# Four-layer transformer forward pass with stick-breaking, sliding-window and dilated attention mixers

A Trainium2 kernel in raw Bass, and a series of changes to it. Each change is traced through the code, then its result is given.

The sync engine streams weights by DMA as units of `UW` = 1024 columns into `RAWS` = 4 raw slots, and `split` turns each unit into a high and a low part in a ring of `RING` = 8 slots that TensorE multiplies from. Token and hidden activations are kept as high and low parts too, and all products land in one PSUM tensor `ps` of eight banks, whose banks are reused from step to step. ScalarE does the exponentials and many PSUM copies, while VectorE does rotations, masked scores, normalization and reductions. Each engine runs its own unrolled stream over the stages; counted semaphores order them, and `Signal.note` fixes in advance which count stands for which step.

## The inputs

The reference program's inputs, by name, type and shape:

~~~text
x: float32 [1, 256, 1024]
p: float32 [4, 1, 256, 256]
ffn1_w_in: float32 [4, 1024, 5632]
ffn1_w_out: float32 [4, 2816, 1024]
ffn2_w_in: float32 [4, 1024, 5632]
ffn2_w_out: float32 [4, 2816, 1024]
ln_g: float32 [4, 3, 1024]
ln_b: float32 [4, 3, 1024]
sb_w_in: float32 [2, 1024, 3072]
sb_w_out: float32 [2, 1024, 1024]
swa_w_in: float32 [1, 1024, 1280]
swa_sinks: float32 [1, 16]
swa_w_out: float32 [1, 1024, 1024]
dil_w_in: float32 [1, 1024, 9216]
dil_w_out: float32 [1, 1024, 1024]
ple_w_proj: float32 [4, 256, 1024]
ple_w_gate: float32 [4, 1024, 1024]
~~~

## The kernel

This version passes the check below. Parts that the changes do not touch are left out, as marked.

~~~python
from contextlib import ExitStack
import concourse.bass as bass
from concourse import mybir
F32 = mybir.dt.float32
F32R = mybir.dt.float32r
I32 = mybir.dt.int32
AX = mybir.AxisListType
ALU = mybir.AluOpType
ACT = mybir.ActivationFunctionType
P = 128
D = 1024
S = 256
NT = S // P
DEPTH = 4
FF = 2816
PLE = 256
HD = 64
HALF = 8
PAIRS = HALF // 2
ALPHA = (2 * DEPTH) ** 0.25
EPS = 1e-5
NEG = -1e30
RING = 8
RAWS = 4
LEAD = 4
UW = 1024
BLK = 512
SUB = 256
NJ = (FF - BLK) // SUB
SW = 3 * P + 2
STEPS = 2 * PAIRS
DIL = ((128, 1), (512, 4), (2048, 16))
NG = len(DIL)
DW = 3 * P
CLS = 4
CW = S // CLS
CONST = {}
# ... lines 38 to 43 left out
CONST_W = _at
def mixer_of(l):
    return ("sb", "swa", "dil")[l % 3]
class Signal:
    def __init__(self, sem):
        self.sem, self.place = sem, {}
    def note(self, *key):
        self.place[key] = len(self.place) + 1
    def at(self, *key):
        return self.place[key]
def steps_of(l):
# ... lines 55 to 63 left out
    return steps
def bank_of(kind, what, hh, g=0):
    if kind == "dil":
        return {"q": 6 if (hh, g) == (1, 0) else 0, "k": 2, "v": (6, 0, 2)[g]}[what]
    if kind == "swa":
        return {"q": 2 * hh, "kv": 4}[what]
    return 2 * hh
def part_bank(what, hh, part):
    if what == "q":
        return 2 + 2 * part * (hh == 0)
    return 4 + 2 * part if hh else 6 - 6 * part
def head_bank(kind, what, hh):
    return 6 if what == "kv" else 2 if (kind, hh) == ("swa", 1) else 4
# ... lines 77 to 82 left out
def build_program(nc, A, out):
    ctx = ExitStack()
    with ctx:
        def sb(name, shape, dt=F32):
            return ctx.enter_context(nc.sbuf_tensor(name, shape, dt))
# ... lines 88 to 112 left out
        place = [0]
        def part(n):
            place[0] += n
            return arena[:, place[0] - n:place[0]]
# ... lines 117 to 132 left out
        xn = arena[:, 0:NT * D].rearrange("p (t n) -> p t n", t=NT)
        sq = arena[:, NT * D:NT * D + D]
        q1t = qT[:, 2].rearrange("p c s -> p (c s)").rearrange("p (t n) -> p t n", t=NT)
        kvt = kT[:, 1:3].rearrange("p g c s -> p (g c s)")[:, 0:NT * 256].rearrange("p (t n) -> p t n", t=NT)
        def pair_buffer(of):
            v = of[:, 1:3].rearrange("p g c s -> p (g c s)")[:, 0:4 * 384]
            return v.rearrange("p (b h n) -> p b h n", b=2, h=2)
        sw = pair_buffer(qT)
        ssp = pair_buffer(kT)
        sa = pair_buffer(vv)
        sph, spl = (v.rearrange("p c t m -> p (c t m)").rearrange("p (b h n) -> p b h n", b=2, h=2) for v in (hth[:, 0:6], htl[:, 0:6]))
        ps = ctx.enter_context(nc.psum_tensor("ps", [P, 8, BLK], F32))
        def zpair(h):
            b = (4, 6)[h % 2]
            return ps[:, b:b + 2, 0:384]
        def sb_o(h):
            return ps[:, h // 2, h % 2 * S:(h % 2 + 1) * S]
        sb_oall = ps[:, 0:2, :].rearrange("p b (c t m) -> p (b c) t m", c=2, t=NT)
        vst = vv[:, 1:3].rearrange("p g t n -> p (g t) n")
        def by_class(of):
            return of.rearrange("p k t m -> p k (t m)").rearrange("p k (w r) -> p k r w", r=CLS)
        def classes(of):
            return of.rearrange("p k t m -> p k (t m)").rearrange("p k (r w) -> p k r w", r=CLS)
        def dil_o():
            return ps[:, 2:4, :].rearrange("p b (c r w) -> p (b c) r w", c=2, r=CLS)
# ... lines 158 to 165 left out
        def y_bank(i, t, c):
            kind, l = stages[i][0:2]
            if kind == "mix" and mixer_of(l) != "dil":
                return (4 if c else {"sb": 2, "swa": 0}[mixer_of(l)]) + t
            return 4 + 2 * t + c
# ... lines 171 to 177 left out
        def signal(name):
            return Signal(ctx.enter_context(nc.semaphore(name)))
        def semaphore(name):
            return ctx.enter_context(nc.semaphore(name))
        landed = [semaphore(f"landed{s}") for s in range(RAWS)]
        hi_done = semaphore("hi_done")
        lo_done = semaphore("lo_done")
        w_used = semaphore("w_used")
        x_landed = [semaphore(f"x_landed{t}") for t in range(NT)]
        i_landed = semaphore("i_landed")
        c_landed = semaphore("c_landed")
        g_landed = semaphore("g_landed")
        b_landed = semaphore("b_landed")
        p_landed = semaphore("p_landed")
        stored = [semaphore(f"stored{t}") for t in range(NT)]
# ... lines 193 to 202 left out
        xph_done = signal("xph_done")
        xpl_done = signal("xpl_done")
        ssq_done = signal("ssq_done")
        rstd_done = signal("rstd_done")
        tok_done = signal("tok_done")
        v_done = signal("v_done")
        v_second = signal("v_second")
        s_done = signal("s_done")
        e_done = signal("e_done")
        p_done = signal("p_done")
        eT_done = signal("eT_done")
        ln_done = signal("ln_done")
        sp_done = signal("sp_done")
# ... lines 216 to 219 left out
        own_act = semaphore("own_act")
        own_dve = semaphore("own_dve")
        mh_done = semaphore("mh_done")
        masks_done = semaphore("masks_done")
# ... lines 224 to 230 left out
        UNITS = u
        NST = len(stages)
# ... lines 233 to 239 left out
        for kind, l, i, u0, n in stages:
# ... lines 241 to 251 left out
            elif kind == "mix":
                at = u0
                for what, hh, g in steps_of(l):
                    if what != "attn":
# ... lines 256 to 262 left out
                                scaled.update(range(at - 4, at))
                        elif what != "v":
                            tok_done.note(what, i, hh, g)
                            th_done.note(what, i, hh, g)
                        if what in ("v", "kv"):
                            v_done.note(i, hh, g)
                            if mixer_of(l) == "dil" and g:
                                v_second.note(i, hh, g)
                        if mixer_of(l) == "dil" and what != "v":
                            t_ready.note(what, i, hh, g)
                        if (mixer_of(l), what, g) == ("dil", "v", NG - 1):
                            for s in range(STEPS):
                                acc_ready.note("z", i, hh, s), s_done.note(i, hh, s), e_done.note(i, hh, s), p_done.note(i, hh, s)
                                t_ready.note("e", i, hh, s), eT_done.note(i, hh, s)
# ... lines 277 to 314 left out
        def wait(eng, sig, *key):
            eng.wait_ge(sig.sem, sig.at(*key))
# ... lines 317 to 320 left out
        def _(sp):
            st = {"u": 0}
            def load(src, rows, cols, ncol):
                u = st["u"]
                st["u"] += 1
                if u >= RAWS:
                    sp.wait_ge(lo_done, u - RAWS + 1)
                nk = UW // ncol
                v = src.rearrange("(k p) n -> p k n", p=P)
                sp.dma_start(view(raw, u % RAWS, ncol), v[:, rows:rows + nk, cols:cols + ncol]).then_inc(landed[u % RAWS], 16)
            def ffn(l, i, win, wout):
                for col in (0, FF):
                    for k in range(0, 8, 2):
# ... lines 334 to 365 left out
            for kind, l, i, u0, n in stages:
# ... lines 367 to 371 left out
                elif kind == "mix":
                    name = mixer_of(l)
                    win, wout = A[f"{name}_w_in"][l // 3], A[f"{name}_w_out"][l // 3]
                    for what, hh, g in steps_of(l):
                        if what == "kv":
                            for k in (0, 4):
                                load(win, k, D, 256)
                        elif what != "attn":
                            col = g * 3 * D + "qkv".index(what) * D + hh * BLK
                            if name == "sb" and what != "v":
                                for part in range(2):
                                    for k in (0, 4):
                                        load(win, k, col + part * SUB, SUB)
                            else:
                                for k in range(0, 8, 2):
                                    load(win, k, col, BLK)
                    norm_load(i)
                    y = [(k, c) for k in range(0, 8, 2) for c in range(2)]
                    if name != "dil":
                        y[0:4] = sorted(y[0:4], key=lambda kc: kc[1])
                    for k, c in y[0:4] + sorted(y[4:8], key=lambda kc: kc[1]):
                        load(wout, k, c * BLK, BLK)
# ... lines 394 to 419 left out
        def _(act):
            st = {"u": 0, "own": 0}
            def own(ins):
                st["own"] += 1
                ins.then_inc(own_act, 1)
                act.wait_ge(own_act, st["own"])
            def split(n=1):
                for _ in range(n):
                    u = st["u"]
                    if u >= UNITS:
                        return
                    st["u"] += 1
                    act.wait_ge(landed[u % RAWS], 16 * (u // RAWS + 1))
                    if u >= RING:
                        act.wait_ge(w_used, u - RING + 1)
                    act.activation(wh[:, u % RING, :], raw[:, u % RAWS, :], ACT.Copy,
                                   scale=HD ** -0.5 if u in scaled else 1.0).then_inc(hi_done, 1)
            def stream_t(key, i, t):
                for c in range(2):
                    wait(act, t_ready, key, i, t, c)
                    act.activation(xh[:, 4 * c:4 * c + 4, t, :], ps[:, x_bank(i, t, c), :].rearrange("p (k m) -> p k m", m=P),
                                   ACT.Copy).then_inc(th_done.sem, 1)
            def hidden_t(i):
                act.wait_ge(t_ready.sem, t_ready.at("h", i))
# ... lines 444 to 446 left out
            def hidden_hi(i, j):
                act.wait_ge(h_done.sem, h_done.at(i, j))
                act.activation(hth[:, h_slot(j):h_slot(j) + 2].rearrange("p c t m -> p c (t m)"), hs, ACT.Copy).then_inc(th_done.sem, 1)
            def silu(i, j):
                if j:
                    act.wait_ge(gs_done.sem, gs_done.at(i, j))
                    ins = act.activation(gs, gs, ACT.Silu)
                else:
                    act.wait_ge(w_used, ends["gate", i, 0])
                    for t in range(NT):
                        ins = act.activation(sg[:, t], ps[:, t, :], ACT.Silu)
                ins.then_inc(silu_done.sem, 1)
            def to(u0, n):
                split(u0 + n - st["u"])
# ... lines 461 to 472 left out
            def boundary(kind, i):
                if kind == "ple":
                    split(1)
                    act.wait_ge(w_used, ends["gate", i])
                    sigmoid(i, 1)
                    split(1)
# ... lines 479 to 497 left out
            def dil(i, u0):
                def exps(hh, s):
                    act.wait_ge(s_done.sem, s_done.at(i, hh, s))
                    for m in range(2):
                        n = 2 * s + m
                        ins = act.activation(dsc[:, s % 3, m], dsc[:, s % 3, m], ACT.Exp, bias=nmx[:, 0, n:n + 1], scale=-1.0,
                                             accum_out=nmx[:, 1, n:n + 1])
                    ins.then_inc(e_done.sem, 1)
                def second_class(hh, g):
                    act.wait_ge(w_used, ends["v", i, hh, g])
                    pair, at = bank_of("dil", "v", hh, g), CW * (2 - g)
                    act.activation(vst[at:at + CW, 1:CLS:2, :], ps[CW:P, pair:pair + 2, :], ACT.Copy).then_inc(v_second.sem, 1)
                def evacuate(hh, s):
                    act.wait_ge(t_ready.sem, t_ready.at("e", i, hh, s))
                    act.activation(eT[:, s % 2], ps[:, 0:2, 0:DW], ACT.Copy).then_inc(eT_done.sem, 1)
                def out_half(hh):
                    act.wait_ge(acc_ready.sem, acc_ready.at("o", i, hh))
                    if hh == 0:
                        act.activation(by_class(o), dil_o(), ACT.Copy).then_inc(o_done.sem, 1)
                    else:
                        act.activation(by_class(xh[:, 4:8]), dil_o(), ACT.Copy).then_inc(th_done.sem, 1)
                for hh in range(2):
                    b = 36 * hh
                    late = None
                    for g in range(NG):
                        for what in "qk":
# ... lines 524 to 529 left out
                            if late == ("q", 0, 2):
                                wait(act, tl_done, "x", i, 1, 1)
                                act.activation(classes(hth), by_class(xh), ACT.Copy).then_inc(xph_done.sem, 1)
                    to(u0, b + 7)
                    copy_t("dil", i, *late)
                    to(u0, b + 8)
                    exps(hh, 0)
                    to(u0, b + 10)
                    exps(hh, 1)
                    to(u0, b + 14)
                    second_class(hh, 1)
                    evacuate(hh, 0)
                    exps(hh, 2)
                    to(u0, b + 16)
                    if hh == 1:
                        half0_out(i)
                    second_class(hh, 2)
                    evacuate(hh, 1)
                    for s in range(2, STEPS):
                        if s + 1 < STEPS:
                            exps(hh, s + 1)
                        evacuate(hh, s)
                        if s >= 6:
                            to(u0, b + 6 + 2 * s)
                    out_half(hh)
            def swa(i, u0):
                def exps(s):
                    act.wait_ge(s_done.sem, s_done.at(i, s))
                    for m in range(2):
                        for t in range(NT):
                            w, n = swa_keys(t, 1), 4 * s + 2 * m + t
                            ins = act.activation(ssc[:, s % 3, m, w], ssc[:, s % 3, m, w], ACT.Exp, bias=nmx[:, 0, n:n + 1], scale=-1.0,
                                                 accum_out=nmx[:, 1, n:n + 1])
                    ins.then_inc(e_done.sem, 1)
                def evacuate(s):
                    act.wait_ge(t_ready.sem, t_ready.at("e", i, s))
                    act.activation(eT[:, s % 2], ps[:, 6:8, 0:3 * P], ACT.Copy).then_inc(eT_done.sem, 1)
                def half_out(hh):
                    act.wait_ge(w_used, ends["q", i, 1, 0])
                    act.wait_ge(acc_ready.sem, acc_ready.at("o", i, hh))
                    act.activation(xh[:, 4 * hh:4 * hh + 4], swa_o(hh), ACT.Copy).then_inc(th_done.sem, 1)
                to(u0, 10)
                copy_t("swa", i, "kv", 0, 0)
                to(u0, 12)
                copy_t("swa", i, "q", 0, 0)
                to(u0, 14)
                exps(0)
                for s in range(STEPS):
                    if s + 1 < STEPS:
                        exps(s + 1)
                    evacuate(s)
                    if s == 1:
                        copy_t("swa", i, "q", 1, 0)
                    if s == 4:
                        half_out(0)
                    if 1 <= s <= 2:
                        to(u0, 14 + s)
                    if s >= 6:
                        to(u0, 11 + s)
                half_out(1)
            def half0_out(i):
                act.wait_ge(w_used, ends["y", i] - 8)
                wait(act, o_done, i)
                act.activation(xh[:, 0:4], o, ACT.Copy).then_inc(th_done.sem, 1)
            def sb(i, u0):
                def logs(hh, h):
# ... lines 596 to 602 left out
                def weights(hh, h):
                    act.wait_ge(cum_done.sem, cum_done.at(i, hh, h))
                    act.activation(sa[:, h % 2], zpair(h), ACT.Exp).then_inc(a_done.sem, 1)
                for hh in range(2):
                    b = 12 * hh
# ... lines 608 to 624 left out
                    if hh == 0:
                        act.activation(o, sb_oall, ACT.Copy).then_inc(o_done.sem, 1)
                    else:
                        act.activation(xh[:, 4:8], sb_oall, ACT.Copy).then_inc(th_done.sem, 1)
            def ple(i):
                split(2)
                wait(act, t_ready, "p", i)
                act.activation(pth[:], ps[:, 0, :].rearrange("p (c t m) -> p c t m", c=2, t=NT), ACT.Copy).then_inc(th_done.sem, 1)
                split(4)
                wait(act, acc_ready, "gate", i)
# ... lines 635 to 642 left out
            for kind, l, i, u0, n in stages:
                assert st["u"] == u0 + LEAD, (kind, st["u"], u0)
                if i == 1:
                    act.wait_ge(c_landed, 16)
                    act.wait_ge(p_landed, 16)
                    act.activation(ident_r[:], ident, ACT.Copy).then_inc(masks_done, 1)
                    act.activation(lower_r[:], const("lower"), ACT.Copy).then_inc(masks_done, 1)
                    act.activation(ones_r[:], const("ones"), ACT.Copy).then_inc(masks_done, 1)
                    act.activation(kill_r[:], const("kill").rearrange("p (b q) -> p b q", b=2), ACT.Copy).then_inc(masks_done, 1)
                if kind in ("ffn1", "ffn2"):
                    act.preload_act_table(ACT.Silu)
# ... lines 654 to 669 left out
        def _(dve):
# ... lines 671 to 704 left out
            def gate_sum(i, j):
                dve.wait_ge(w_used, ends["gate", i, j])
                dve.tensor_reduce(gs, ps[:, 0:2, :].rearrange("p c (r n) -> p c n r", r=2), AX.X, ALU.add).then_inc(gs_done.sem, 1)
            def hidden(i, j):
                dve.wait_ge(w_used, ends["up", i, j])
                if j:
                    own(dve.tensor_reduce(us, ps[:, 2:4, :].rearrange("p c (r n) -> p c n r", r=2), AX.X, ALU.add))
# ... lines 712 to 718 left out
            def to(u0, n):
                split(u0 + n - st["u"])
# ... lines 721 to 734 left out
            def y_wait(kind, i, t, c):
                if t == 0:
                    wait(dve, acc_ready, "y", i, c)
                else:
                    dve.wait_ge(w_used, ends["y", i] - (0 if c else 1 if kind == "ple" else 2))
            def residual(kind, i, t, c):
                y_wait(kind, i, t, c)
# ... lines 742 to 744 left out
            def center(i, t, ins):
# ... lines 746 to 751 left out
                dve.scalar_tensor_tensor(xn[:, t, :], x[:, t, :], nmean[:, t, :], gb[:, 0, :], ALU.add,
                                         ALU.mult).then_inc(xn_done.sem, 1)
            def scale(i, t):
                wait(dve, xn_done, i, t)
                wait(dve, rstd_done, i, t)
# ... lines 757 to 768 left out
            def boundary(kind, i):
# ... lines 770 to 785 left out
                stream_t("x", i + 1, 1)
            def rotate(dst, bank, n, cs, t):
                c = const(cs[0])[:, t * 32:(t + 1) * 32].unsqueeze(1).broadcast_to((P, 2 * n, 32))
                r = const(cs[1])[:, t * HD:(t + 1) * HD].rearrange("p (w d) -> p w d", w=2).unsqueeze(1).broadcast_to((P, n, 2, 32))
# ... lines 790 to 798 left out
            def tokens(kind, what, i, hh, g):
                dve.wait_ge(w_used, ends[what, i, hh, g])
                pair = bank_of(kind, what, hh, g)
                if what in ("q", "k", "kv"):
                    for t in range(NT):
                        if what == "kv":
                            d = kvt[:, t, :].rearrange("p (h w d) -> p h w d", h=2, w=2)
                            rotate([d[:, :, 0, :], d[:, :, 1, :]], pair + t, 2, ("ck", "rk"), t)
                        else:
                            rotate([qk[:, t, :].rearrange("p (h d) -> p h d", d=HD)], pair + t, 8,
                                   ("cq", "rq") if what == "q" else ("ck", "rk"), t)
                    dve.sem_inc(tok_done.sem, 1)
                if what == "v" and g == 0:
                    ins = dve.tensor_copy(vv[:, 0, :, :], ps[:, pair:pair + 2, :])
                    ins.then_inc(v_done.sem, 1)
                elif what == "v":
                    at = CW * (g - 1)
                    dve.tensor_copy(vst[at:at + CW, 0:CLS:2, :], ps[0:CW, pair:pair + 2, :]).then_inc(v_done.sem, 1)
                if what == "kv":
                    ins = dve.tensor_copy(vv[:, 0, :, 0:P], ps[:, pair:pair + 2, P:2 * P])
                    ins.then_inc(v_done.sem, 1)
            def dil(i, u0):
                def scores(hh, s):
                    dve.wait_ge(acc_ready.sem, acc_ready.at("z", i, hh, s))
                    if s >= 3:
                        dve.wait_ge(t_ready.sem, t_ready.at("e", i, hh, s - 3))
                    mask = const("dil")[:, s % NT * DW:(s % NT + 1) * DW]
                    for m in range(2):
                        n = 2 * s + m
                        ins = dve.tensor_tensor_reduce(dsc[:, s % 3, m], ps[:, 4 + 2 * (s % 2) + m, 0:DW], mask, -1.0, -NEG, ALU.add, ALU.min,
                                                       nmx[:, 0, n:n + 1])
                    ins.then_inc(s_done.sem, 1)
                def normalize(hh, s):
                    dve.wait_ge(e_done.sem, e_done.at(i, hh, s))
                    own(dve.reciprocal(nmx[:, 3, 2 * s:2 * s + 2], nmx[:, 1, 2 * s:2 * s + 2]))
                    for m in range(2):
                        ins = dve.tensor_scalar(dsc[:, s % 3, m], dsc[:, s % 3, m], nmx[:, 3, 2 * s + m:2 * s + m + 1], None, ALU.mult)
                    ins.then_inc(p_done.sem, 1)
                for hh in range(2):
                    b = 36 * hh
                    for g in range(NG):
                        for what in "qk":
# ... lines 841 to 843 left out
                            if (what, hh, g) == ("q", 0, 2):
                                dve.tensor_copy(classes(htl), by_class(xl)).then_inc(xpl_done.sem, 1)
                    to(u0, b + 8)
                    tokens("dil", "v", i, hh, 0)
# ... lines 848 to 851 left out
                    tokens("dil", "v", i, hh, 1)
                    normalize(hh, 0)
                    scores(hh, 2)
                    to(u0, b + 14)
                    normalize(hh, 1)
                    to(u0, b + 16)
                    tokens("dil", "v", i, hh, 2)
                    normalize(hh, 2)
                    if hh == 1:
                        half0_out(i)
                    scores(hh, 3)
                    scores(hh, 4)
                    for s in range(3, STEPS):
                        normalize(hh, s)
                        if s + 2 < STEPS:
                            scores(hh, s + 2)
                        if s >= 6:
                            to(u0, b + 6 + 2 * s)
                dve.wait_ge(th_done.sem, th_done.at("o", i, 1))
                dve.tensor_tensor(by_class(xl[:, 4:8]), dil_o(), by_class(xh[:, 4:8]).bitcast(F32), ALU.subtract).then_inc(tl_done.sem, 1)
            def swa(i, u0):
                def scores(s):
                    dve.wait_ge(acc_ready.sem, acc_ready.at("z", i, s))
                    if s >= 3:
                        dve.wait_ge(t_ready.sem, t_ready.at("e", i, s - 3))
                    dve.tensor_copy(ssc[:, s % 3, :, P:SW:2 * P + 1], nsink[:, 2 * s:2 * s + 2].unsqueeze(2).broadcast_to((P, 2, NT)))
                    for m in range(2):
                        for t in range(NT):
                            n = 4 * s + 2 * m + t
                            ins = dve.tensor_tensor_reduce(ssc[:, s % 3, m, swa_keys(t, 0)], ps[:, swa_z(s) + m, swa_tile(t)],
                                                           const("swa")[:, swa_tile(t)], -1.0, nsink[:, 2 * s + m:2 * s + m + 1],
                                                           ALU.add, ALU.min, nmx[:, 0, n:n + 1])
                    ins.then_inc(s_done.sem, 1)
                def normalize(s):
                    dve.wait_ge(e_done.sem, e_done.at(i, s))
                    own(dve.reciprocal(nmx[:, 3, 4 * s:4 * s + 4], nmx[:, 1, 4 * s:4 * s + 4]))
                    for t in range(NT):
                        p_ = ssc[:, s % 3, :, swa_keys(t, 0)]
                        ins = dve.tensor_tensor(p_, p_, nmx[:, 3, 4 * s + t:4 * s + 4:2].unsqueeze(2).broadcast_to((P, 2, (t + 1) * P)),
                                                ALU.mult)
                    ins.then_inc(p_done.sem, 1)
                def second_q(t):
                    if t == 0:
                        dve.wait_ge(acc_ready.sem, acc_ready.at("q", i))
                    else:
                        dve.wait_ge(w_used, ends["q", i, 1, 0])
                    rotate([q1t[:, t, :].rearrange("p (h d) -> p h d", d=HD)], bank_of("swa", "q", 1) + t, 8, ("cq", "rq"), t)
                def half_out(hh):
                    dve.wait_ge(th_done.sem, th_done.at("o", i, hh))
                    dve.tensor_tensor(xl[:, 4 * hh:4 * hh + 4], swa_o(hh), xh[:, 4 * hh:4 * hh + 4].bitcast(F32),
                                      ALU.subtract).then_inc(tl_done.sem, 1)
                to(u0, 8)
                tokens("swa", "kv", i, 0, 0)
                to(u0, 10)
                tokens("swa", "q", i, 0, 0)
                to(u0, 12)
                second_q(0)
                to(u0, 13)
                scores(0)
                scores(1)
                for s in range(STEPS):
                    normalize(s)
                    if s == 5:
                        half_out(0)
                    if s == 1:
                        second_q(1)
                        dve.sem_inc(tok_done.sem, 1)
                    if s + 2 < STEPS:
                        scores(s + 2)
                    if 2 <= s <= 4:
                        to(u0, 12 + s)
                    if s >= 6:
                        to(u0, 11 + s)
                half_out(1)
            def half0_out(i):
                wait(dve, th_done, "o", i, 0)
                dve.tensor_tensor(xl[:, 0:4], o, xh[:, 0:4].bitcast(F32), ALU.subtract).then_inc(tl_done.sem, 1)
            def sb(i, u0):
                def soft(hh, h):
                    dve.wait_ge(ln_done.sem, ln_done.at(i, hh, h))
                    own(dve.scalar_tensor_tensor(ssp[:, h % 2], zpair(h), 0.0, sw[:, h % 2], ALU.max, ALU.add))
                    own(dve.tensor_copy(sph[:, h % 2], ssp[:, h % 2]))
                    dve.tensor_tensor(spl[:, h % 2], ssp[:, h % 2], sph[:, h % 2].bitcast(F32), ALU.subtract).then_inc(sp_done.sem, 1)
                def summed(what, hh, part):
                    dve.wait_ge(w_used, ends[what, i, hh, 0, part])
                    bank = part_bank(what, hh, part)
                    dst = (qT if what == "q" else kT)[:, 0, 2 * part:2 * part + 2, :]
                    dve.tensor_reduce(dst, ps[:, bank:bank + 2, :].rearrange("p c (r n) -> p c n r", r=2), AX.X, ALU.add).then_inc(tok_done.sem, 1)
                to(u0, 10)
                tokens("sb", "v", i, 0, 0)
# ... lines 942 to 999 left out
        def _(pe):
# ... lines 1001 to 1015 left out
            def run(items, by_tile, y=(), before=None):
                u = st["u"]
                st["u"] += len(items)
                if by_tile:
                    for t in range(NT):
                        for n, it in enumerate(items):
                            if before:
                                before(t, n)
                            if t == 0:
                                ready(u + n)
                            ins = unit(u + n, t, *it(t))
                            if t == NT - 1:
                                ins.then_inc(w_used, 1)
                            elif n in y:
                                ins.then_inc(acc_ready.sem, 1)
                else:
                    for n, it in enumerate(items):
                        ready(u + n)
                        for t in range(NT):
                            if before:
                                before(t, n)
                            ins = unit(u + n, t, *it(t))
                        ins.then_inc(w_used, 1)
# ... lines 1039 to 1126 left out
            def head_t(kind, i, what, hh, g):
                wait(pe, tok_done, what, i, hh, g)
                pair = head_bank(kind, what, hh)
                src = kvt if what == "kv" else q1t if (kind, hh) == ("swa", 1) else qk
# ... lines 1131 to 1133 left out
            def swa(i):
                def z(s):
                    if s > 1:
                        pe.wait_ge(s_done.sem, s_done.at(i, s - (1 if s > 2 else 2)))
                    for t in range(NT):
                        for m in range(2):
                            pb = slice(HD * m, HD * (m + 1))
                            ins = pe.matmul(ps[:, swa_z(s) + m, swa_tile(t)], qT[pb, s // PAIRS, s % PAIRS, t * P:(t + 1) * P],
                                            kT[pb, 0, s // PAIRS, 0:(t + 1) * P], start=True, stop=True)
                    ins.then_inc(acc_ready.sem, 1)
                def tr(s):
                    pe.wait_ge(p_done.sem, p_done.at(i, s))
                    if s:
                        pe.wait_ge(eT_done.sem, eT_done.at(i, s - 1))
                    else:
                        pe.wait_ge(s_done.sem, s_done.at(i, 1))
                    for m in range(2):
                        for b in range(3):
                            at = b * P + (b > 0)
                            ins = pe.transpose(ps[:, 6 + m, b * P:(b + 1) * P], ssc[:, s % 3, m, at:at + P], ident)
                    ins.then_inc(t_ready.sem, 1)
                def av(s):
                    pe.wait_ge(eT_done.sem, eT_done.at(i, s))
                    hh = s // PAIRS
                    d = slice(hh * HD, (hh + 1) * HD)
                    for kb in range(2):
                        for m in range(2):
                            out_ = swa_o(hh)[HD * m:HD * (m + 1), s % PAIRS, kb:NT, :]
                            ins = pe.matmul(out_.rearrange("p t m -> p (t m)"), vv[:, 0, kb, d], eT[:, s % 2, m, 2 * kb * P:(2 + kb) * P],
                                            start=kb == 0, stop=kb == 1)
                    if s % PAIRS == PAIRS - 1:
                        ins.then_inc(acc_ready.sem, 1)
# ... lines 1166 to 1169 left out
                run(q0[2:3], False)
                pe.wait_ge(v_done.sem, v_done.at(i, 0, 0))
                head_t("swa", i, "kv", 0, 0)
                run(q0[3:4], False)
# ... lines 1174 to 1202 left out
            def dil(i):
                def z(hh, s):
                    if s >= 2:
                        pe.wait_ge(s_done.sem, s_done.at(i, hh, s - 2))
                    c, t = s // NT, s % NT
                    bank = 4 + 2 * (s % 2)
                    for g in range(NG):
                        for r in range(2):
                            own = slice((2 * t + r) * CW, (2 * t + r + 1) * CW)
                            keys = own if g else slice(0, S)
                            at = S + CW * ((g - 1) ^ r) if g else 0
                            for m in range(2):
                                pb = slice(HD * m, HD * (m + 1))
                                ins = pe.matmul(ps[r * CW:(r + 1) * CW, bank + m, at:at + keys.stop - keys.start], qT[pb, g, c, own],
                                                kT[pb, g, c, keys], start=True, stop=True)
                    ins.then_inc(acc_ready.sem, 1)
                def tr(hh, s):
                    pe.wait_ge(p_done.sem, p_done.at(i, hh, s))
                    if s:
                        pe.wait_ge(eT_done.sem, eT_done.at(i, hh, s - 1))
                    for m in range(2):
                        ins = transposes(dsc[:, s % 3, m], 3, m, s % NT)
                    ins.then_inc(t_ready.sem, 1)
                def av(hh, s):
                    pe.wait_ge(eT_done.sem, eT_done.at(i, hh, s))
                    c, t = s // NT, s % NT
                    for kb in range(2):
                        for m in range(2):
                            d = slice((2 * c + m) * HD, (2 * c + m + 1) * HD)
                            out_ = ps[HD * m:HD * (m + 1), 2 + c // 2, c % 2 * S + t * P:c % 2 * S + (t + 1) * P]
                            pe.matmul(out_, vv[:, 0, kb, d], eT[:, s % 2, m, kb * P:(kb + 1) * P], start=kb == 0, stop=kb == 1)
                    for r in range(2):
                        for m in range(2):
                            d = slice((2 * c + m) * HD, (2 * c + m + 1) * HD)
                            at = c % 2 * S + t * P + r * CW
                            out_ = ps[HD * m:HD * (m + 1), 2 + c // 2, at:at + CW]
                            ins = pe.matmul(out_, vst[:, 2 * t + r, d], eT[:, s % 2, m, S + r * CW:S + (r + 1) * CW], start=False,
                                            stop=r == 1, skip_group_check=True)
                    return ins
                y = y_items(8, xh, xl)
                for hh in range(2):
                    copied = pending = None
                    for g in range(NG):
                        for what in "qk":
# ... lines 1247 to 1250 left out
                            else:
                                if (what, hh, g) == ("k", 1, 0):
                                    pe.wait_ge(o_done.sem, o_done.at(i))
                                if g and (what, hh, g) != ("q", 1, 1):
                                    pe.wait_ge(tok_done.sem, tok_done.at(what, i, hh, g - 1))
                                run(items[0:3], False)
                                if copied:
# ... lines 1258 to 1263 left out
                    if hh == 1:
                        pe.wait_ge(tok_done.sem, tok_done.at("q", i, 1, 0))
                    run(v0[0:3], False)
                    pe.wait_ge(th_done.sem, th_done.at(*copied))
# ... lines 1268 to 1270 left out
                    z(hh, 0)
                    pe.wait_ge(tok_done.sem, tok_done.at("q", i, hh, 2))
                    pe.wait_ge(xph_done.sem, xph_done.at(i))
                    pe.wait_ge(xpl_done.sem, xpl_done.at(i))
                    run(v1[0:2], False)
                    pe.wait_ge(v_done.sem, v_done.at(i, hh, 0))
                    z(hh, 1)
                    run(v1[2:4], False)
                    z(hh, 2)
                    pe.wait_ge(tok_done.sem, tok_done.at("k", i, hh, 2))
                    run(v2[0:2], False)
                    pe.wait_ge(v_done.sem, v_done.at(i, hh, 1))
                    pe.wait_ge(v_second.sem, v_second.at(i, hh, 1))
                    tr(hh, 0)
                    run(v2[2:4], False)
                    z(hh, 3)
                    tr(hh, 1)
                    pe.wait_ge(v_done.sem, v_done.at(i, hh, 2))
                    pe.wait_ge(v_second.sem, v_second.at(i, hh, 2))
                    av(hh, 0)
                    for s in range(2, STEPS):
                        if s + 2 < STEPS:
                            z(hh, s + 2)
                        tr(hh, s)
                        av(hh, s - 1)
# ... lines 1296 to 1308 left out
                run([y[4], y[6], y[5], y[7]], True, y=(1, 3), before=closing(i))
            def sb(i):
                def z(hh, h):
                    for m in range(2):
                        pb = slice(HD * m, HD * (m + 1))
                        q, k = qT[pb, 0, h, :], kT[pb, 0, h, :]
                        pe.matmul(zpair(h)[:, m, 0:S], k[:, 0:P], q, start=True, stop=False)
                        pe.matmul(zpair(h)[:, m, S:S + P], k[:, P:S], q[:, P:S], start=False, stop=False)
                    for m in range(2):
                        ins = pe.matmul(zpair(h)[:, m, :].rearrange("p (b q) -> p b q", q=P)[:, 0:3:2, :], ident_r[:], kill_r[:],
                                        start=False, stop=True)
                    ins.then_inc(acc_ready.sem, 1)
                def cum(hh, h):
                    pe.wait_ge(sp_done.sem, sp_done.at(i, hh, h))
                    for m in range(2):
                        for of in (sph, spl):
                            pe.matmul(zpair(h)[:, m, :], lower_r[:], of[:, h % 2, m, :], start=False, stop=False, skip_group_check=True)
                    for m in range(2):
                        for of in (sph, spl):
                            ins = pe.matmul(zpair(h)[:, m, P:2 * P], ones_r[:], of[:, h % 2, m, 2 * P:3 * P], start=False,
                                            stop=of is spl, skip_group_check=True)
                    ins.then_inc(cum_done.sem, 1)
                def av(hh, h):
                    pe.wait_ge(a_done.sem, a_done.at(i, hh, h))
                    for m in range(2):
                        a = sa[:, h % 2, m, :]
                        c = slice((2 * h + m) * HD, (2 * h + m + 1) * HD)
                        out_ = sb_o(h)[HD * m:HD * (m + 1), :]
                        pe.matmul(out_, vv[:, 0, 0, c], a[:, 0:S], start=True, stop=False)
                        ins = pe.matmul(out_[:, P:S], vv[:, 0, 1, c], a[:, S:S + P], start=False, stop=True)
                    return ins
                y = y_items(8, xh, xl, banks=lambda t, c: y_bank(i, t, c))
                for hh in range(2):
                    v = col_items(bank_of("sb", "v", hh), BLK)
                    if hh == 0:
                        run(v, True, before=opening(i, 2))
                        for what, part in (("q", 0), ("q", 1), ("k", 0)):
                            by_column(0, part_bank(what, 0, part))
                            by_column(1, part_bank(what, 0, part))
                        pe.wait_ge(v_done.sem, v_done.at(i, 0, 0))
                        by_column(0, part_bank("k", 0, 1))
                    else:
                        for part in range(2):
                            by_column(0, part_bank("k", 1, part))
                            by_column(1, part_bank("k", 1, part))
                        pe.wait_ge(tok_done.sem, tok_done.at("q", i, 1, 0, 1))
                        run(v[0:1], False)
                    pe.wait_ge(masks_done, 4)
                    pe.wait_ge(tok_done.sem, tok_done.at("k", i, hh, 0, hh))
                    z(hh, 0)
                    z(hh, 1)
                    if hh == 0:
                        by_column(1, part_bank("k", 0, 1))
                        by_column(0, part_bank("q", 1, 0))
                        by_column(1, part_bank("q", 1, 0))
                        pe.wait_ge(tok_done.sem, tok_done.at("k", i, 0, 0, 1))
                    else:
                        run(v[1:4], False)
                    cum(hh, 0)
                    cum(hh, 1)
                    pe.wait_ge(v_done.sem, v_done.at(i, hh, 0))
                    if hh == 1:
                        pe.wait_ge(o_done.sem, o_done.at(i))
# ... lines 1372 to 1377 left out
                    if hh == 0:
                        pe.wait_ge(tok_done.sem, tok_done.at("q", i, 1, 0, 0))
                        by_column(0, part_bank("q", 1, 1))
                    else:
# ... lines 1382 to 1457 left out
_INS = ['x', 'p', 'ffn1_w_in', 'ffn1_w_out', 'ffn2_w_in', 'ffn2_w_out', 'ln_g', 'ln_b', 'sb_w_in', 'sb_w_out',
        'swa_w_in', 'swa_sinks', 'swa_w_out', 'dil_w_in', 'dil_w_out', 'ple_w_proj', 'ple_w_gate']
def kernel(**inputs):
# ... lines 1461 to 1468 left out
    for name in _INS + ["consts"]:
        a = arrays[f"in_{name}"]
        aps[name] = nc.dram_tensor(f"in_{name}", a.shape, mybir.dt.from_np(a.dtype), kind="ExternalInput").ap()
    out = nc.dram_tensor("out_dram", (1, S, D), F32, kind="ExternalOutput").ap()
# ... lines 1473 to 1476 left out
~~~

## The check

Each version is built for the chip and then run in the instruction-level simulator with its race detector on. The run must end, and the outputs must be finite and agree with the reference within bounds. A version can fail by a data race (a PSUM bank conflict among them), a semaphore race, a deadlock, NaN or inf, wrong values, a read of memory that it has not written, or a refusal by the build. The simulator fills memory that was never written with NaN and refuses most reads of bytes that still belong to an earlier tile.

## Change 1, to the kernel above

~~~diff
--- before.py
+++ after.py
@@ -206,7 +206,6 @@
         rstd_done = signal("rstd_done")
         tok_done = signal("tok_done")
         v_done = signal("v_done")
-        v_second = signal("v_second")
         s_done = signal("s_done")
         e_done = signal("e_done")
         p_done = signal("p_done")
@@ -266,8 +265,6 @@
                             th_done.note(what, i, hh, g)
                         if what in ("v", "kv"):
                             v_done.note(i, hh, g)
-                            if mixer_of(l) == "dil" and g:
-                                v_second.note(i, hh, g)
                         if mixer_of(l) == "dil" and what != "v":
                             t_ready.note(what, i, hh, g)
                         if (mixer_of(l), what, g) == ("dil", "v", NG - 1):
@@ -503,10 +500,6 @@
                         ins = act.activation(dsc[:, s % 3, m], dsc[:, s % 3, m], ACT.Exp, bias=nmx[:, 0, n:n + 1], scale=-1.0,
                                              accum_out=nmx[:, 1, n:n + 1])
                     ins.then_inc(e_done.sem, 1)
-                def second_class(hh, g):
-                    act.wait_ge(w_used, ends["v", i, hh, g])
-                    pair, at = bank_of("dil", "v", hh, g), CW * (2 - g)
-                    act.activation(vst[at:at + CW, 1:CLS:2, :], ps[CW:P, pair:pair + 2, :], ACT.Copy).then_inc(v_second.sem, 1)
                 def evacuate(hh, s):
                     act.wait_ge(t_ready.sem, t_ready.at("e", i, hh, s))
                     act.activation(eT[:, s % 2], ps[:, 0:2, 0:DW], ACT.Copy).then_inc(eT_done.sem, 1)
@@ -537,20 +530,18 @@
                     to(u0, b + 10)
                     exps(hh, 1)
                     to(u0, b + 14)
-                    second_class(hh, 1)
                     evacuate(hh, 0)
                     exps(hh, 2)
                     to(u0, b + 16)
                     if hh == 1:
                         half0_out(i)
-                    second_class(hh, 2)
                     evacuate(hh, 1)
                     for s in range(2, STEPS):
                         if s + 1 < STEPS:
                             exps(hh, s + 1)
                         evacuate(hh, s)
-                        if s >= 6:
-                            to(u0, b + 6 + 2 * s)
+                        if 3 <= s <= 6:
+                            to(u0, b + 14 + s)
                     out_half(hh)
             def swa(i, u0):
                 def exps(s):
@@ -812,8 +803,10 @@
                     ins = dve.tensor_copy(vv[:, 0, :, :], ps[:, pair:pair + 2, :])
                     ins.then_inc(v_done.sem, 1)
                 elif what == "v":
-                    at = CW * (g - 1)
-                    dve.tensor_copy(vst[at:at + CW, 0:CLS:2, :], ps[0:CW, pair:pair + 2, :]).then_inc(v_done.sem, 1)
+                    for r in range(2):
+                        at = r if g == 1 else 1 - r
+                        ins = dve.tensor_copy(vst[at * CW:(at + 1) * CW, r:CLS:2, :], ps[r * CW:(r + 1) * CW, pair:pair + 2, :])
+                    ins.then_inc(v_done.sem, 1)
                 if what == "kv":
                     ins = dve.tensor_copy(vv[:, 0, :, 0:P], ps[:, pair:pair + 2, P:2 * P])
                     ins.then_inc(v_done.sem, 1)
@@ -855,8 +848,8 @@
                     to(u0, b + 14)
                     normalize(hh, 1)
                     to(u0, b + 16)
+                    normalize(hh, 2)
                     tokens("dil", "v", i, hh, 2)
-                    normalize(hh, 2)
                     if hh == 1:
                         half0_out(i)
                     scores(hh, 3)
@@ -865,8 +858,8 @@
                         normalize(hh, s)
                         if s + 2 < STEPS:
                             scores(hh, s + 2)
-                        if s >= 6:
-                            to(u0, b + 6 + 2 * s)
+                        if s >= 4:
+                            to(u0, b + 13 + s)
                 dve.wait_ge(th_done.sem, th_done.at("o", i, 1))
                 dve.tensor_tensor(by_class(xl[:, 4:8]), dil_o(), by_class(xh[:, 4:8]).bitcast(F32), ALU.subtract).then_inc(tl_done.sem, 1)
             def swa(i, u0):
@@ -1206,15 +1199,17 @@
                         pe.wait_ge(s_done.sem, s_done.at(i, hh, s - 2))
                     c, t = s // NT, s % NT
                     bank = 4 + 2 * (s % 2)
-                    for g in range(NG):
+                    for m in range(2):
+                        pb = slice(HD * m, HD * (m + 1))
+                        pe.matmul(ps[:, bank + m, 0:S], qT[pb, 0, c, t * P:(t + 1) * P], kT[pb, 0, c, :], start=True, stop=True)
+                    for g in (1, 2):
                         for r in range(2):
                             own = slice((2 * t + r) * CW, (2 * t + r + 1) * CW)
-                            keys = own if g else slice(0, S)
-                            at = S + CW * ((g - 1) ^ r) if g else 0
+                            at = S + CW * ((g - 1) ^ r)
                             for m in range(2):
                                 pb = slice(HD * m, HD * (m + 1))
-                                ins = pe.matmul(ps[r * CW:(r + 1) * CW, bank + m, at:at + keys.stop - keys.start], qT[pb, g, c, own],
-                                                kT[pb, g, c, keys], start=True, stop=True)
+                                ins = pe.matmul(ps[r * CW:(r + 1) * CW, bank + m, at:at + CW], qT[pb, g, c, own], kT[pb, g, c, own],
+                                                start=True, stop=True)
                     ins.then_inc(acc_ready.sem, 1)
                 def tr(hh, s):
                     pe.wait_ge(p_done.sem, p_done.at(i, hh, s))
@@ -1280,13 +1275,11 @@
                     pe.wait_ge(tok_done.sem, tok_done.at("k", i, hh, 2))
                     run(v2[0:2], False)
                     pe.wait_ge(v_done.sem, v_done.at(i, hh, 1))
-                    pe.wait_ge(v_second.sem, v_second.at(i, hh, 1))
                     tr(hh, 0)
                     run(v2[2:4], False)
                     z(hh, 3)
                     tr(hh, 1)
                     pe.wait_ge(v_done.sem, v_done.at(i, hh, 2))
-                    pe.wait_ge(v_second.sem, v_second.at(i, hh, 2))
                     av(hh, 0)
                     for s in range(2, STEPS):
                         if s + 2 < STEPS:
~~~

The change drops `second_class` and `v_second`, has `tokens` copy both class halves into `vst`, merges `z`'s group-0 matmuls, and moves `normalize(hh, 2)` and several `to` calls. Two things are to be checked: whether `v_done` alone orders both copies before `tr` and `av` reuse their banks and `av` reads `vst`, and whether the moved `to` and `normalize` calls leave no circular wait.

For group 1, `tokens` copies partitions 0 to 63 of banks 0 and 1 to rows 0 to 63 of planes 0 and 2, then partitions 64 to 127 to rows 64 to 127 of planes 1 and 3. Group 2 uses banks 2 and 3 with the row halves swapped. The one `v_done` increment sits on the second copy, whose PSUM input starts in quadrant 2 after one from quadrant 0. The Trainium skill, page "VectorE: DVE Perf Modes", says such an instruction is held until every earlier one has finished. So `v_done` covers both copies before `tr(hh, 0)` takes banks 0 and 1 and the `av` calls take banks 2 and 3.

`normalize(hh, 2)` needs `exps(hh, 2)`, which follows `evacuate(hh, 0)` and so `tr(hh, 0)`; none needs group 2's `v_done`. ScalarE reaches `b + 17` to `b + 20` at `s` = 3 to 6, VectorE one step later. Those units' loads need `lo_done` four units back, inside `to(u0, b + 16)`. Their ring slots need the units eight back, the four of `v2`, which TensorE runs before `tr(hh, 1)`. No circle closes.

Verdict: it passes the check.

Result: the version passed the check.

## Change 2, on top of change 1

~~~diff
--- before.py
+++ after.py
@@ -375,13 +375,8 @@
                                 load(win, k, D, 256)
                         elif what != "attn":
                             col = g * 3 * D + "qkv".index(what) * D + hh * BLK
-                            if name == "sb" and what != "v":
-                                for part in range(2):
-                                    for k in (0, 4):
-                                        load(win, k, col + part * SUB, SUB)
-                            else:
-                                for k in range(0, 8, 2):
-                                    load(win, k, col, BLK)
+                            for k in range(0, 8, 2):
+                                load(win, k, col, BLK)
                     norm_load(i)
                     y = [(k, c) for k in range(0, 8, 2) for c in range(2)]
                     if name != "dil":
@@ -429,8 +424,7 @@
                     act.wait_ge(landed[u % RAWS], 16 * (u // RAWS + 1))
                     if u >= RING:
                         act.wait_ge(w_used, u - RING + 1)
-                    act.activation(wh[:, u % RING, :], raw[:, u % RAWS, :], ACT.Copy,
-                                   scale=HD ** -0.5 if u in scaled else 1.0).then_inc(hi_done, 1)
+                    act.activation(wh[:, u % RING, :], raw[:, u % RAWS, :], ACT.Copy).then_inc(hi_done, 1)
             def stream_t(key, i, t):
                 for c in range(2):
                     wait(act, t_ready, key, i, t, c)
~~~

The change loads the `sb` mixer's query and key weights as `BLK`-wide units instead of `SUB`-wide parts, and drops the `scale` argument from `split`. Two things are to be checked: whether each `wh` slot holds the rows and columns that `by_column` and `summed` take it to hold, and whether the `sb` query weights listed in `scaled` still receive the factor `HD ** -0.5`.

With `BLK`, `load` computes `nk = UW // ncol` = 2, so a unit holds 2 row blocks of 512 columns; with `SUB` it held 4 row blocks of 256. A projection is four units either way, so every semaphore count still matches and the run ends. TensorE gives each part two `by_column` calls, one unit each, and `summed` adds the two halves of each bank into `qT` or `kT` at `2 * part:2 * part + 2`. Part 0 therefore owes 256 columns summed over `D` = 1024 rows, which is eight blocks of 128. Its two units now hold row blocks 0 and 1, then 2 and 3. Blocks 4 to 7 lie in part 1's units, so no reading of part 0's slots yields its sum.

The units in `scaled` are now copied into `wh` at 1.0 where `HD ** -0.5` = 0.125 belongs, so their high part is eight times too large. Whether VectorE's low part makes up for that is not shown, but the DMA has already put the wrong rows into `raw` before `split` copies them. `z` multiplies these queries and keys, and the output is finite but wrong.

Verdict: it gives wrong values.

Result: the version gave wrong values.

~~~text
output 0 (1, 256, 1024): relative error 1.105e-01 (under 2e-2 is asked for); farthest at (0, 170, 431): 1.982184648513794 for 1.378806233406067
~~~

## Change 3, to the kernel above

~~~diff
--- before.py
+++ after.py
@@ -136,15 +136,19 @@
         kvt = kT[:, 1:3].rearrange("p g c s -> p (g c s)")[:, 0:NT * 256].rearrange("p (t n) -> p t n", t=NT)
         def pair_buffer(of):
             v = of[:, 1:3].rearrange("p g c s -> p (g c s)")[:, 0:4 * 384]
-            return v.rearrange("p (b h n) -> p b h n", b=2, h=2)
+            return v.rearrange("p (b n) -> p b n", b=2)
         sw = pair_buffer(qT)
         ssp = pair_buffer(kT)
         sa = pair_buffer(vv)
-        sph, spl = (v.rearrange("p c t m -> p (c t m)").rearrange("p (b h n) -> p b h n", b=2, h=2) for v in (hth[:, 0:6], htl[:, 0:6]))
+        sph, spl = (v.rearrange("p c t m -> p (c t m)").rearrange("p (b n) -> p b n", b=2) for v in (hth[:, 0:6], htl[:, 0:6]))
         ps = ctx.enter_context(nc.psum_tensor("ps", [P, 8, BLK], F32))
         def zpair(h):
             b = (4, 6)[h % 2]
-            return ps[:, b:b + 2, 0:384]
+            return ps[:, b:b + 2, :].rearrange("p b n -> p (b n)")[:, 0:768]
+        def first_keys(of, m):
+            return of[:, 0:512].rearrange("p (t m q) -> p t m q", t=NT, m=2)[:, :, m, :]
+        def second_keys(of, m):
+            return of[:, 512 + m * P:512 + (m + 1) * P]
         def sb_o(h):
             return ps[:, h // 2, h % 2 * S:(h % 2 + 1) * S]
         sb_oall = ps[:, 0:2, :].rearrange("p b (c t m) -> p (b c) t m", c=2, t=NT)
@@ -1312,30 +1316,28 @@
                     for m in range(2):
                         pb = slice(HD * m, HD * (m + 1))
                         q, k = qT[pb, 0, h, :], kT[pb, 0, h, :]
-                        pe.matmul(zpair(h)[:, m, 0:S], k[:, 0:P], q, start=True, stop=False)
-                        pe.matmul(zpair(h)[:, m, S:S + P], k[:, P:S], q[:, P:S], start=False, stop=False)
-                    for m in range(2):
-                        ins = pe.matmul(zpair(h)[:, m, :].rearrange("p (b q) -> p b q", q=P)[:, 0:3:2, :], ident_r[:], kill_r[:],
-                                        start=False, stop=True)
+                        pe.matmul(first_keys(zpair(h), m), k[:, 0:P], q.rearrange("p (t q) -> p t q", t=NT), start=m == 0, stop=False)
+                        pe.matmul(second_keys(zpair(h), m), k[:, P:S], q[:, P:S], start=m == 0, stop=False)
+                    for half in (slice(0, 2 * P), slice(512, 512 + 2 * P)):
+                        ins = pe.matmul(zpair(h)[:, half], ident_r[:], kill_r[:].rearrange("p b q -> p (b q)"), start=False, stop=True)
                     ins.then_inc(acc_ready.sem, 1)
                 def cum(hh, h):
                     pe.wait_ge(sp_done.sem, sp_done.at(i, hh, h))
-                    for m in range(2):
+                    z = zpair(h)
+                    for block in (slice(0, 512), slice(512, 768)):
                         for of in (sph, spl):
-                            pe.matmul(zpair(h)[:, m, :], lower_r[:], of[:, h % 2, m, :], start=False, stop=False, skip_group_check=True)
-                    for m in range(2):
-                        for of in (sph, spl):
-                            ins = pe.matmul(zpair(h)[:, m, P:2 * P], ones_r[:], of[:, h % 2, m, 2 * P:3 * P], start=False,
-                                            stop=of is spl, skip_group_check=True)
+                            pe.matmul(z[:, block], lower_r[:], of[:, h % 2, block], start=False, stop=False, skip_group_check=True)
+                    for of in (sph, spl):
+                        ins = pe.matmul(z[:, 256:512], ones_r[:], of[:, h % 2, 512:768], start=False, stop=of is spl, skip_group_check=True)
                     ins.then_inc(cum_done.sem, 1)
                 def av(hh, h):
                     pe.wait_ge(a_done.sem, a_done.at(i, hh, h))
                     for m in range(2):
-                        a = sa[:, h % 2, m, :]
+                        a = sa[:, h % 2]
                         c = slice((2 * h + m) * HD, (2 * h + m + 1) * HD)
                         out_ = sb_o(h)[HD * m:HD * (m + 1), :]
-                        pe.matmul(out_, vv[:, 0, 0, c], a[:, 0:S], start=True, stop=False)
-                        ins = pe.matmul(out_[:, P:S], vv[:, 0, 1, c], a[:, S:S + P], start=False, stop=True)
+                        pe.matmul(out_.rearrange("p (t q) -> p t q", t=NT), vv[:, 0, 0, c], first_keys(a, m), start=True, stop=False)
+                        ins = pe.matmul(out_[:, P:S], vv[:, 0, 1, c], second_keys(a, m), start=False, stop=True)
                     return ins
                 y = y_items(8, xh, xl, banks=lambda t, c: y_bank(i, t, c))
                 for hh in range(2):
~~~

The change packs the `sb` score pair into 768 contiguous columns, interleaving the two heads, and rewrites `z`, `cum` and `av` for that layout. Two things are to be checked: whether `start=m == 0` makes head 1's first write to each bank overwrite while head 0's values survive, and whether every block gets its own `kill_r`, `lower_r` and `ones_r` terms.

At `h` = 0, head 0 writes columns 0 to 127 and 256 to 383 of bank 4 and columns 0 to 127 of bank 5, with `start=True`. That clears the written bits of each whole bank and sets them only for the addressed columns. Head 1 addresses other columns, where the bits are clear, so its writes, taken one after another, would overwrite there and spare head 0's values.

The two `kill_r` matmuls cover 0:256 and 512:768, the four diagonal blocks. `lower_r` covers all 768 columns, and `ones_r` adds the second keys' sums into 256:512 for both heads. Every block gets its terms.

What decides is the bank. `pb` is partitions 0 to 63 for head 0 and 64 to 127 for head 1, two row tiles of the array, and `first_keys` puts both outputs in bank 4 on all 128 partitions. No wait stands between those matmuls. The Trainium skill, page "PSUM — Partial Sum Buffer", says different row tiles cannot access one bank and quadrant together and software must order them. Head 1's first matmul races head 0's.

Verdict: it fails with a data race.

Result: the version failed with a data race.

~~~text
PsumBankConflict: PSUM bank conflict (core 0): PE WRITE(ps) and the earlier PE WRITE(ps) both use PSUM bank 4, partitions 0-31, and nothing orders them: the earlier instruction is PE instruction #1137 and engine PE is only synchronized with PE instructions through #1120. PSUM collision: two Tensor Engine matmuls from different row tiles (stationary operands at SBUF partitions 0 and 64, tiling mode 64x128) write the same PSUM bank quadrant (partitions 0-127 and 0-127) without ordering. The PE array runs different row tiles of one tiling mode concurrently; on trn2 this is NRT error 1004 (PSUM_COLLISION) at 4 or more fp32 columns per matmul and silently wrong sums at 1-2 columns. Order the two with a semaphore wait, or put them on different banks. (neuron-cc's scheduler fences such pairs, in a pass concourse does not run; Tile serializes the accesses to each PSUM bank.)
[cut]
~~~
